# A change to a kernel

A Trainium2 kernel in raw Bass. Each change is traced through the code before it is run; then its result is given, and at the end why.

## The inputs

From the reference program:

~~~python
D_MODEL = 1024
BATCH = 1
SEQ = 256
DEPTH = 2
F32 = jnp.float32
EPS = 1e-6
N_MEM = 256
N_BRANCH = 4
MAX_POS_OFFSET = 1024
W_A = 512
W_S = 512
S5_GROUP = 16
S5_GROUPS = W_S // S5_GROUP
S5_STATE = 64
MLA_HEADS = 8
Q_LORA = 256
KV_LORA = 256
QK_NOPE = 64
QK_ROPE = 32
V_DIM = 64
ROPE_BASE = 10000.0
Q_BLOCK = 128
W_H = 512
HY_ORDER = 2
HY_EMB = 33
HY_BANDS = (HY_EMB - 1) // 2
HY_FO = 64
HY_FAST_DECAY = 0.3
HY_SLOW_DECAY = 1.5
HY_TARGET = 1e-2
N_IN_A = 3 * W_A
N_IN_S = W_S
N_IN_M = Q_LORA + KV_LORA + QK_ROPE
N_IN_H = 3 * W_H
N_IN_G = N_BRANCH * D_MODEL
N_IN = N_IN_A + N_IN_S + N_IN_M + N_IN_H + N_IN_G
IN_SPLITS = [N_IN_A, N_IN_A + N_IN_S, N_IN_A + N_IN_S + N_IN_M, N_IN_A + N_IN_S + N_IN_M + N_IN_H]
XA_HEADS = 4
XA_DH = 128
N_GROUPS = 4
EXP_PER_GROUP = 8
N_EXPERTS = N_GROUPS * EXP_PER_GROUP
TOP_K = 2
D_FF_E = 256
kernel_name = "hybrid_parallel_gated_encoder"
~~~

The reference program's inputs, by name, type and shape:

~~~text
x: float32 [1, 256, 1024]
mem: float32 [1, 256, 1024]
positions: int32 [1, 256]
mix_norm: float32 [2, 1024]
w_in: float32 [2, 1024, 8224]
gate_bias: float32 [2, 4, 1024]
conv_a: float32 [2, 3, 512]
w_out_a: float32 [2, 512, 1024]
s5_lambda_re: float32 [2, 2, 32, 64]
s5_lambda_im: float32 [2, 2, 32, 64]
s5_log_step: float32 [2, 2, 32]
s5_b_re: float32 [2, 2, 32, 64, 16]
s5_b_im: float32 [2, 2, 32, 64, 16]
s5_c_re: float32 [2, 2, 32, 16, 64]
s5_c_im: float32 [2, 2, 32, 16, 64]
s5_d: float32 [2, 512]
s5_w_glu: float32 [2, 512, 2048]
mla_q_norm: float32 [2, 256]
mla_w_q_b: float32 [2, 256, 768]
mla_kv_norm: float32 [2, 256]
mla_w_kv_b: float32 [2, 256, 1024]
mla_w_o: float32 [2, 512, 1024]
hy_conv: float32 [2, 3, 1536]
hy_f_w1: float32 [2, 33, 64]
hy_f_b1: float32 [2, 64]
hy_f_w2: float32 [2, 64, 64]
hy_f_b2: float32 [2, 64]
hy_f_w3: float32 [2, 64, 2048]
hy_f_freq: float32 [2, 64]
hy_bias: float32 [2, 2, 512]
hy_w_out: float32 [2, 512, 1024]
w_mix_out: float32 [2, 1024, 1024]
xa_norm: float32 [2, 1024]
mem_norm: float32 [1024]
xa_w_q: float32 [2, 1024, 512]
xa_w_kv: float32 [2, 1024, 1024]
xa_w_o: float32 [2, 512, 1024]
moe_norm: float32 [2, 1024]
moe_w_group: float32 [2, 1024, 4]
moe_b_group: float32 [2, 4]
moe_w_expert: float32 [2, 1024, 32]
moe_b_expert: float32 [2, 32]
moe_w_gate: float32 [2, 32, 1024, 256]
moe_w_up: float32 [2, 32, 1024, 256]
moe_w_down: float32 [2, 32, 256, 1024]
final_norm: float32 [1024]
~~~

## The kernel

This version passes the check below. Parts that the changes do not touch are left out, as marked.

~~~python
import math
from contextlib import ExitStack
import numpy as np
import concourse.bass as bass
from concourse import mybir
F32 = mybir.dt.float32
I32 = mybir.dt.int32
ALU = mybir.AluOpType
ACT = mybir.ActivationFunctionType
X_AXIS = mybir.AxisListType.X
P = 128
EPS = 1e-6
ROUND = 1.5 * 2.0 ** 23
INV_TWO_PI = 1.0 / (2.0 * math.pi)
SIN_SCALE = 6.2831845
DEPTH, D, T = 2, 1024, 256
KT = D // P
TT = T // P
W = 512
WT = W // P
STATE_TILES = 16
ALL_TILES = 2 * STATE_TILES
HEADS, NOPE, ROPE, VD = 8, 64, 32, 64
QK = NOPE + ROPE
LORA = 256
XH, XD = 4, 128
BRANCH = 4
GROUPS, PER_GROUP, FF = 4, 8, 256
EXPERTS = GROUPS * PER_GROUP
HY_EMB, HY_FO, HY_ORDER = 33, 64, 2
NFFT = 2 * T
MLA_SCALE = float(QK) ** -0.5
XA_SCALE = float(XD) ** -0.5
COL_A, COL_S = 0, 3 * W
COL_M = COL_S + W
COL_KR = COL_M + 2 * LORA
COL_H = COL_KR + ROPE
COL_G = COL_H + 3 * W
# ... lines 39 to 47 left out
SLOT, RING = 2048, 6
# ... lines 49 to 93 stand in the diff
        LAST_USE[(_n, _i)] = (_n, 2 * _i + 1)
# ... lines 95 to 97 left out
for _i in range(4):
# ... lines 99 to 101 left out
for _i in range(ALL_TILES):
    _h = 3 + _i * TILE_HALVES // ALL_TILES
    TILE_SLOTS.setdefault((IN_ORDER[9 + _h // 2], _h % 2), []).append(_i)
class Signal:
    def __init__(self, sem, per_layer, unit=1, base=0):
        self.sem, self.per_layer, self.unit, self.base, self.count = sem, per_layer, unit, base, 0
    def __call__(self, l, n):
        return self.sem, l * (self.per_layer * self.unit) + (self.base + n * self.unit)
    def rise(self):
        self.count += 1
        return self.sem, self.unit
    def last(self, l):
        return self(l, self.count)
# ... lines 115 to 122 left out
def encoder(nc, a, out):
    with ExitStack() as ctx:
        def sb(name, shape, dt=F32):
            return ctx.enter_context(nc.sbuf_tensor(name, shape, dt))
        def semaphore(name):
            return ctx.enter_context(nc.semaphore(name))
        def signal(name, per_layer, unit=1, base=0):
            return Signal(semaphore(name), per_layer, unit, base)
# ... lines 131 to 133 left out
        hT = sb("hT", [P, KT, T])
# ... lines 135 to 138 left out
        u_bwd = sb("u_bwd", [P, WT, T])
        latent = sb("latent", [P, 4, T])
        krope_raw = sb("krope_raw", [P, 2, T])
        waves_r = sb("waves_r", [P, 2, T])
        rope_t = sb("rope_t", [P, 2, 2, T])
        arena = sb("arena", [P, 8192])
# ... lines 145 to 149 left out
        dft = sb("dft", [P, TT, NFFT])
        idft = sb("idft", [P, 4, T])
        decay = sb("decay", [P, TT, W])
# ... lines 153 to 157 left out
        filter_w = sb("filter_w", [HY_FO, 3, HY_FO])
# ... lines 159 to 161 left out
        bias = sb("bias", [1, GROUPS + EXPERTS])
        rt = sb("rt", [P, 400])
        stat = sb("stat", [P, 3, HEADS, 2])
        k_scale = sb("k_scale", [P, WT])
        upto = sb("upto", [P, P])
        crowded = sb("crowded", [1, 1], I32)
        psum = ctx.enter_context(nc.psum_tensor("psum", [P, 8, 512], F32))
        eps = small[:, 0:1]
# ... lines 170 to 173 left out
        def view(buf, at, *shape):
            v = buf[:, at:at + int(np.prod(shape))]
            names = "abcd"[:len(shape)]
            if len(shape) == 1:
                return v
            return v.rearrange(f"p ({' '.join(names)}) -> p {' '.join(names)}",
                               **{n: s for n, s in zip(names, shape)})
        gate = view(gates, 0, BRANCH * KT, T)
        p_b, p_c, xin = view(pa, 0, WT, T), view(pa, WT * T, WT, T), view(pa, 2 * WT * T, WT, T + 2)
        positions = krope_raw[64:96, 0, :].bitcast(I32)
        embed = krope_raw[0:HY_EMB, 1, :]
        s5_rows = waves_r[0:ALL_TILES].rearrange("p a b -> p (a b)")[:, 0:2 * P + 2]
        s5_w = view(pa, 512, 12, P)[0:ALL_TILES]
# ... lines 187 to 193 stand in the diff
        b_blk = view(gates, 1024, 2, ALL_TILES, 2, 16)
# ... lines 195 to 209 left out
        oT = view(arena, 7168, 4, T)
# ... lines 211 to 213 left out
        k_sd = view(arena, 2560, 2, TT, W)
        seq_tok = view(arena, 4608, TT, W)
        spec = view(arena, 5632, 4, W)
        k_fb = view(pa, 0, 2, TT, W)
# ... lines 218 to 224 stand in the diff
        hid = view(arena, 1024, 2, T)
# ... lines 226 to 231 left out
        merged = hT
# ... lines 233 to 246 left out
        s5_loaded, route_loaded = signal("s5_matrices_loaded", 4, 16), signal("route_loaded", 7, 16)
# ... lines 248 to 253 left out
        vec = {n: signal("vector_" + n, k, base=2 * (n == "hid")) for n, k in VECTOR.items()}
# ... lines 255 to 260 left out
        moe_up = signal("expert_up_product", 2 * EXPERTS, base=2 * EXPERTS)
        moe_down = signal("expert_down_product", EXPERTS, base=EXPERTS)
        moe_out = signal("scattered_product", 1)
# ... lines 264 to 270 stand in the diff
            return product(l, JOB_AT[job] + 1)
        def reads(job, sig):
            freed.setdefault(job, []).append((sig, sig.count))
        def col(name, i, rows=slice(0, P)):
            return par[rows, PAR[name] + i:PAR[name] + i + 1]
        block = ctx.enter_context(nc.Block())
        def load_small(eng, l):
            for name in ("mix_norm", "gate_bias", "conv_a", "s5_d", "mla_q_norm", "mla_kv_norm", "hy_conv",
                         "hy_bias", "xa_norm", "moe_norm"):
                w = a[name][l]
                src = w.rearrange("(k p) -> k p", p=P) if len(w.shape) == 1 else w.rearrange("b (k p) -> (b k) p", p=P)
                eng.dma_start(par_rows[PAR[name]:PAR[name] + src.shape[0], l, :], src).then_inc(small_loaded, 16)
# ... lines 283 to 289 left out
        def _(sp):
            def load(l, i):
# ... lines 292 to 298 left out
                if name[:3] == "in_":
                    first = {"s": COL_S, "h": COL_H, "a": COL_A, "m": COL_M, "g": COL_G}[name[3]]
                    w, c0, k, c = "w_in", first + n * IN_COLS, KT, IN_COLS
                elif name == "filter":
                    sp.dma_start(ring[0:HY_FO, s, :], a["hy_f_w3"][l]).then_inc(*slot_loaded[s].rise())
                    return
                elif name == "glu":
                    w, c0, k, c = "s5_w_glu", (n % 2) * D + (n // 2) * 512, WT, 512
                else:
# ... lines 308 to 311 left out
                               "xa_o": ("xa_w_o", WT, 512)}[name]
# ... lines 313 to 322 stand in the diff
                             (view(arena, 2048, TT, D), a["mem"][0].rearrange("(k p) d -> p k d", p=P))):
                sp.dma_start(dst, src).then_inc(x_loaded, 16)
            sp.wait_ge(cleared, 3)
            load_small(sp, 1)
            with sp.Fori(0, DEPTH) as l:
                sp.wait_ge(moe_down.sem, l * EXPERTS + EXPERTS)
                for i, chunk in enumerate(CHUNKS):
                    if i >= RING:
                        sp.wait_ge(*done(l, LAST_USE[CHUNKS[i - RING]]))
                    load(l, i)
                sp.wait_ge(*done(l, ("xa_o", 3)))
                for j in range(TURN):
# ... lines 335 to 342 stand in the diff
                g.memset(t, 0.0).then_inc(cleared, 1)
            for dst, src in ((small[:], a["c_small"]), (swap[:], a["c_swap"]), (upto[:], a["c_upto"]), (clock[:], a["c_clock"]),
# ... lines 345 to 348 left out
                g.dma_start(dst, src).then_inc(consts_loaded, 16)
            with g.Fori(0, DEPTH) as l:
                def step(ins):
                    ins.then_inc(*pool_step.rise())
                def link(ins):
                    ins.then_inc(*pool_step.rise())
                    g.wait_ge(*pool_step.last(l))
# ... lines 356 to 386 left out
        def _(sc):
            def evacuate(l, dst, src, job, sig, func=ACT.Identity, last=True, **kw):
                sc.wait_ge(*done(l, job))
                sc.activation(dst, src, func, **kw).then_inc(*sig.rise())
                if last:
                    reads(job, sig)
# ... lines 393 to 408 left out
            def root(l, job, width, tiles=1):
                evacuate(l, rstd[:, 0:tiles, :], bank(job)[:, 0:tiles * T].rearrange("p (a t) -> p a t", a=tiles),
                         job, act["root"], ACT.Sqrt, bias=eps, scale=1.0 / width)
            def attention(l, name, heads, scale, first, o_of):
                def exps(h):
                    sc.wait_ge(*vec["max"](l, first + h + 1))
                    for q in range(TT):
                        if h >= 2:
                            sc.wait_ge(*done(l, (name + "_tr", h - 2)))
                        evacuate(l, prob[:, h % 2, q, :], bank2((name + "_sc", h))[:, q, :], (name + "_sc", h), act["exp"],
                                 ACT.Exp, last=q == TT - 1, bias=stat[:, 0, h, q:q + 1], scale=scale,
                                 accum_out=stat[:, 1, h, q:q + 1])
                def output(h):
                    dst, src = o_of(h, bank((name + "_pv", h)))
                    evacuate(l, dst, src, (name + "_pv", h), act["o"])
                exps(0)
                exps(1)
                for i in range(TT):
                    evacuate(l, v_tok[:, i, :], bank((name + "_v", i)), (name + "_v", i), act["v"])
                for h in range(heads):
                    if h >= 2:
                        sc.wait_ge(*done(l, (name + "_pv", h - 2)))
                    evacuate(l, probT[:, h % 2], bank2((name + "_tr", h)), (name + "_tr", h), act["probT"])
                    if h + 2 < heads:
                        exps(h + 2)
                    if h:
                        output(h - 1)
                output(heads - 1)
            with sc.Fori(0, DEPTH) as l:
# ... lines 438 to 472 left out
                for job in IN_ORDER[9:]:
# ... lines 474 to 483 left out
                    else:
# ... lines 485 to 495 stand in the diff
                    evacuate(l, kT[0:NOPE, 2 * i:2 * i + 2, :], bank2(("mla_k", i))[0:NOPE], ("mla_k", i), act["knope"])
                def o_mla(h, b):
# ... lines 498 to 518 stand in the diff
                root(l, ("xa_sum", 0), D)
# ... lines 520 to 527 left out
                sc.activation(r["gdiff"], r["gdiff"], ACT.Exp).then_inc(*act["rexp"].rise())
                sc.wait_ge(*vec["r12"](l, 1))
                sc.activation(r["ex"], r["ex"], ACT.Exp).then_inc(*act["rexp"].rise())
# ... lines 531 to 573 left out
        def _(v):
# ... lines 575 to 600 left out
            with v.Fori(0, DEPTH) as l:
# ... lines 602 to 605 left out
                def link(ins, *jobs):
                    step(ins, *jobs)
                    v.wait_ge(*vector_step.last(l))
                def result(name, ins, *jobs, settle=True):
                    ins.then_inc(*vec[name].rise())
                    for job in jobs:
                        reads(job, vec[name])
                    if settle:
                        v.wait_ge(*vec[name].last(l))
# ... lines 615 to 617 left out
                def norm_x(root_n, gain):
                    v.wait_ge(*act["root"](l, root_n))
# ... lines 620 to 626 stand in the diff
                    square_x(i)
# ... lines 628 to 705 left out
                    result("bu_used", v.tensor_tensor(prod[:, 1], bu[:, ::-1, :], tile2(sin), ALU.mult), settle=False)
# ... lines 707 to 727 left out
                def merge(job, b, i):
# ... lines 729 to 750 stand in the diff
                    result("lat", v.scalar_tensor_tensor(latent[:, k, :], latent[:, k, :],
# ... lines 752 to 755 left out
                step(v.tensor_tensor(one[:, 0, :], krope_raw[64:96, 0, :], cos, ALU.mult))
# ... lines 757 to 813 stand in the diff
                        step(v.tensor_tensor(spec[:, i], bank(c), k_cos[:, i], ALU.mult))
# ... lines 815 to 822 stand in the diff
                        job = (f"vi{o}", i)
                        v.wait_ge(*done(l, job))
                        for j in range(2):
# ... lines 826 to 828 left out
                            link(v.scalar_tensor_tensor(mix_t[:, j, :], bank2(job)[:, j, :], k_scale[:, ch:ch + 1],
# ... lines 830 to 841 stand in the diff
                attention("xa", XH, XA_SCALE, HEADS)
# ... lines 843 to 933 left out
        def _(pe):
# ... lines 935 to 950 left out
            pe.transpose(psum[:, 1, 0:2 * KT], ends_rows, ident[0:2 * KT, 0:2 * KT]).then_inc(start_pe, 1)
            pe.wait_ge(start_act, 3)
            pe.wait_ge(start_dve, 8)
            for k in range(KT):
                ins = pe.matmul(psum[:, 2, 0:T], ones[:], hT[:, k, :], start=k == 0, stop=k == KT - 1)
# ... lines 956 to 965 stand in the diff
                def chunk(name, n=0):
                    i = CHUNK_AT[(name, n)]
                    pe.wait_ge(*slot_loaded[i % RING](l, dmas_upto[(name, n)]))
# ... lines 969 to 986 stand in the diff
                    for k in range(KT):
# ... lines 988 to 996 left out
                def s5_in(i):
                    d, j, q = i // STATE_TILES, i % STATE_TILES // 4, i % 4
                    rows = slice(32 * q, 32 * q + 32)
# ... lines 1000 to 1005 left out
                    ins.then_inc(*s5_bu.rise())
                def s5_out(i):
                    d, j, q = i // STATE_TILES, i % STATE_TILES // 4, i % 4
                    rows = slice(32 * q, 32 * q + 32)
# ... lines 1010 to 1012 left out
                    for ri in range(2):
# ... lines 1014 to 1020 stand in the diff
                            ins = pe.matmul(b[:, q * T:(q + 1) * T], qT[0:rows, h, q * P:(q + 1) * P], kT[0:rows, h, :],
                                            start=True, stop=True)
                        finish(ins)
                    def output(h):
                        b = begin((name + "_pv", h))
                        pe.wait_ge(*act["probT"](l, first + h + 1))
                        if h == 0:
                            pe.wait_ge(*act["v"](l, v_done))
                        o = b[vd * h % P:vd * h % P + vd, 0:T]
                        for kt in range(TT):
                            ins = pe.matmul(o, v_tok[:, kt, h * vd:(h + 1) * vd], probT[:, h % 2, kt, :],
                                            start=kt == 0, stop=kt == TT - 1)
                        finish(ins)
                    scores(0)
                    scores(1)
                    values()
                    for h in range(heads):
                        b = begin((name + "_tr", h))
                        pe.wait_ge(*vec["p"](l, 2 * (first + h) + 2))
                        for kt in range(TT):
                            for q in range(TT):
                                ins = pe.transpose(b[:, kt * T + q * P:kt * T + (q + 1) * P],
                                                   prob[:, h % 2, q, kt * P:(kt + 1) * P], ident[:])
# ... lines 1044 to 1055 stand in the diff
                    ins = pe.matmul(b[:, n * ALL_TILES:(n + 1) * ALL_TILES], s5_w[:, i, :], ident[0:ALL_TILES, 0:ALL_TILES],
# ... lines 1057 to 1069 left out
                for job in IN_ORDER[9:]:
# ... lines 1071 to 1076 left out
                    else:
                        def tiles(j):
# ... lines 1079 to 1084 left out
                                    s5_out(i - 2)
# ... lines 1086 to 1099 stand in the diff
                for name, i in MLA_QK:
# ... lines 1101 to 1110 left out
                def mla_values():
# ... lines 1112 to 1116 left out
                        finish(ins)
# ... lines 1118 to 1159 stand in the diff
                        pe.wait_ge(*vec["z"](l, 2))
# ... lines 1161 to 1172 stand in the diff
                        for j in range(2):
                            for f in range(4):
# ... lines 1175 to 1190 stand in the diff
                        ins = project(b[:, j * T:(j + 1) * T], split(chunk("xa_kv", 2 * n + j), KT, 256), memT, KT, 0)
                    finish(ins)
                xa_keys(0)
# ... lines 1194 to 1200 stand in the diff
                        for h in range(XH):
# ... lines 1202 to 1207 left out
                pe.wait_ge(*act["o"](l, HEADS + XH))
# ... lines 1209 to 1326 left out
        for sig in [product, vector_step, pool_step, route_loaded, moe_out, dense_cw, dense_cw_out, s5_bu, s5_y, s5_loaded, *act.values(), *vec.values(), *gps.values()]:
# ... lines 1328 to 1347 left out
    dft = np.concatenate([cos, sin], axis=1)
# ... lines 1349 to 1354 left out
    embed = np.concatenate([t_norm[:, None], np.cos(a), -np.sin(a)], axis=-1).T
    deltas = np.abs(np.linspace(math.log(1e-2) / 1.5, math.log(1e-2) / 0.3, W))
    decay = np.exp(-t_norm.astype(f8)[:, None] * deltas)
# ... lines 1358 to 1374 left out
~~~

## The check

Each version is built for the chip and then run in the instruction-level simulator with its race detector on. The run must end, and the outputs must be finite and agree with the reference within bounds. A version can fail by a data race, a semaphore race, a deadlock, NaN or inf, wrong values, a read of memory that it has not written, or a refusal by the build. The simulator fills memory that was never written with NaN and refuses most reads of bytes that still belong to an earlier tile.

## Change 1, to the kernel above

~~~diff
--- before.py
+++ after.py
@@ -49,45 +49,52 @@
 IN_COLS = 256
 IN_ORDER = ([("in_s", 0), ("in_a", 0), ("in_s", 1)] + [("in_h", i) for i in range(6)] + [("in_k", 0)]
             + [("in_a", i) for i in range(1, 6)] + [("in_m", i) for i in range(2)] + [("in_g", i) for i in range(16)])
-CHUNKS = (IN_ORDER + [("out_a", 0), ("out_a", 1), ("mla_q", 0), ("mla_kv", 0), ("mla_o", 0), ("mla_o", 1),
-                      ("filter", 0), ("hy_out", 0), ("hy_out", 1)]
-          + [("glu", i) for i in range(4)] + [("mix", i) for i in range(4)]
+CHUNKS = (IN_ORDER + [("out_a", 0), ("out_a", 1), ("mla_q", 0), ("mla_kv", 0), ("filter", 0),
+                      ("mla_o", 0), ("mla_o", 1)]
+          + [("glu", i) for i in range(4)] + [("hy_out", 0), ("hy_out", 1)] + [("mix", i) for i in range(4)]
           + [("xa_q", i) for i in range(2)] + [("xa_kv", i) for i in range(4)] + [("xa_o", i) for i in range(2)])
 CHUNK_AT = {c: i for i, c in enumerate(CHUNKS)}
 MOE_AT = -(-len(CHUNKS) // RING) * RING
 TURN = 2
 TURNS = EXPERTS // TURN
-CAP = 112
+CAP = 96
 GROUP_TURNS = PER_GROUP // TURN
 assert 3 * TURN == RING
-def attention_jobs(name, heads):
+def attention_jobs(name, heads, between={}):
     jobs = [(name + "_sc", 0), (name + "_sc", 1), (name + "_v", 0), (name + "_v", 1)]
     for h in range(heads):
         jobs.append((name + "_tr", h))
         if h + 2 < heads:
             jobs.append((name + "_sc", h + 2))
+        jobs += between.get(h, [])
         if h:
             jobs.append((name + "_pv", h - 1))
     return jobs + [(name + "_pv", heads - 1)]
-def hyena_jobs(o):
-    return ([(f"kf{o}", i) for i in range(4)] + [(f"kn{o}", 0)] + [(f"kd{o}", i) for i in range(5)]
-            + [(f"vt{o}", i) for i in range(2)] + [(f"vd{o}", i) for i in range(4)] + [(f"vi{o}", i) for i in range(2)])
-MLA_QK = [("mla_q", 0), ("mla_q", 1), ("mla_qs", 0), ("mla_q", 2), ("mla_qs", 1), ("mla_q", 3), ("mla_qs", 2),
-          ("mla_k", 0), ("mla_qs", 3), ("mla_k", 1), ("mla_k", 2), ("mla_k", 3)]
+def jobs_of(name, *ns):
+    return [(name, n) for n in ns]
+KF_HEADS = {1 + i: [("kf0", i)] for i in range(4)}
+HYENA = (jobs_of("mla_o", 0, 1) + jobs_of("kd0", *range(5)) + jobs_of("kn0", 0) + jobs_of("mla_o", 2, 3)
+         + jobs_of("vt0", 0, 1) + jobs_of("vd0", *range(4)) + jobs_of("kf1", *range(4)) + jobs_of("glu", 0, 1)
+         + jobs_of("vi0", 0, 1) + jobs_of("glu", 2, 3) + jobs_of("vt1", 0, 1) + jobs_of("kd1", *range(5))
+         + jobs_of("kn1", 0) + jobs_of("vd1", *range(4)) + jobs_of("glu", 4, 5) + jobs_of("vi1", 0, 1)
+         + jobs_of("glu", 6, 7) + jobs_of("hy_out", *range(4)))
+MLA_QK = (jobs_of("mla_q", *range(4)) + [("mla_k", 0), ("mla_qs", 0), ("mla_k", 1), ("mla_qs", 1),
+                                         ("mla_k", 2), ("mla_qs", 2), ("mla_k", 3), ("mla_qs", 3)])
 TILE_HALVES = 44
 JOBS = ([("mix_sum", 0)] + IN_ORDER[:6]
         + [("s5_par", 0)] + IN_ORDER[6:9] + [("s5_b", i) for i in range(4)] + [("s5_c", i) for i in range(4)] + IN_ORDER[9:]
-        + [("out_a", i) for i in range(4)]
-        + [("mla_sum", 0)] + MLA_QK
-        + attention_jobs("mla", HEADS) + [("mla_o", i) for i in range(4)]
-        + [("filt", 0), ("filt", 1)] + hyena_jobs(0) + hyena_jobs(1) + [("hy_out", i) for i in range(4)]
-        + [("glu", i) for i in range(8)] + [("mix", i) for i in range(4)]
+        + [("filt", 0), ("out_a", 0), ("filt", 1), ("mla_sum", 0)] + jobs_of("out_a", 1, 2, 3) + MLA_QK
+        + attention_jobs("mla", HEADS, KF_HEADS) + HYENA + [("mix", i) for i in range(4)]
         + [("xa_k", 0), ("xa_sum", 0), ("xa_k", 1), ("xa_q", 0), ("xa_q", 1)]
         + attention_jobs("xa", XH) + [("xa_o", i) for i in range(4)]
         + [("moe_sum", 0), ("route", 0)] + [("h_tok", i) for i in range(4)] + [("rank", 0)]
         + [("gather", i) for i in range(KT)] + [("back", i) for i in range(2)] + [("cw", i) for i in range(EXPERTS // 4)])
 JOB_AT = {j: i for i, j in enumerate(JOBS)}
-JOB_BANKS, FIRST_JOB_BANK = 4, 4
+BANK, BANK_BEFORE, _last = {}, {}, {}
+for _i, _j in enumerate(JOBS):
+    BANK[_j] = 4 + _i % 4 if _i < JOB_AT[("filt", 0)] else _i % 8
+    BANK_BEFORE[_j] = _last.get(BANK[_j])
+    _last[BANK[_j]] = _j
 LAST_USE = {c: c for c in CHUNKS}
 for _n in ("out_a", "mla_o", "hy_out", "xa_o"):
     for _i in range(2):
@@ -187,7 +194,7 @@
         latent_flat = latent[:].rearrange("p a b -> p (a b)")
         par_rows = view(latent_flat, 0, DEPTH, P)
         ends_rows = latent_flat[0:2 * KT, 256:256 + P]
-        filter_h = latent[0:HY_FO]
+        filter_h = u_bwd[0:HY_FO]
         conv_t = rope_t[:].rearrange("p a b t -> p (a b) t")
         ys = u_fwd
         b_raw = view(gates, 0, 2, ALL_TILES, 16)
@@ -218,7 +225,7 @@
         k_sq = view(pa, 2048, TT, W)
         spec_t = view(pa, 2048, 2, W)
         z_hy = u_bwd
-        glu_s = view(arena, 0, 2, T)
+        glu_s = (rope_t[:, 1], view(arena, 7680, 2, T))
         mix_t = rope_t[:, 0]
         silu = view(arena, 0, 2, T)
         hid_t = view(arena, 512, 2, T)
@@ -264,7 +271,7 @@
         dense_cw, dense_cw_out = signal("dense_weight_product", EXPERTS // 2), signal("dense_weight_scalar", EXPERTS // 2)
         freed = {}
         def bank(job):
-            return psum[:, FIRST_JOB_BANK + JOB_AT[job] % JOB_BANKS, :]
+            return psum[:, BANK[job], :]
         def bank2(job):
             return bank(job).rearrange("p (a b) -> p a b", a=2)
         def done(l, job):
@@ -313,10 +320,14 @@
                     c0 = n * c
                 sp.dma_start(ring[:, s, 0:k * c].rearrange("p (k c) -> p k c", k=k),
                              a[w][l].rearrange("(k p) c -> p k c", p=P)[:, :, c0:c0 + c]).then_inc(*slot_loaded[s].rise())
-            def expert(l, e, s):
+            def expert(l, e, s, gate_free=None, down_free=None):
+                if gate_free:
+                    sp.wait_ge(*gate_free)
                 for j, w in enumerate(("moe_w_gate", "moe_w_up")):
                     sp.dma_start(ring[:, s + j, :].rearrange("p (k c) -> p k c", k=KT),
                                  a[w][l][e].rearrange("(k p) c -> p k c", p=P)).then_inc(*slot_loaded[s + j].rise())
+                if down_free:
+                    sp.wait_ge(*down_free)
                 sp.dma_start(ring[:, s + 2, :].rearrange("p (k c) -> p k c", k=2),
                              a["moe_w_down"][l][e].rearrange("(k p) c -> p k c", p=P)).then_inc(*slot_loaded[s + 2].rise())
             for dst, src in ((ident[:], a["c_ident"]), (view(arena, 0, TT, D), a["x"][0].rearrange("(k p) d -> p k d", p=P)),
@@ -335,8 +346,9 @@
                     expert(l, j, 3 * j)
                 with sp.Fori(1, TURNS) as t:
                     for j in range(TURN):
-                        sp.wait_ge(moe_down.sem, l * EXPERTS + t * TURN + (EXPERTS - TURN + j + 1))
-                        expert(l, t * TURN + j, 3 * j)
+                        expert(l, t * TURN + j, 3 * j,
+                               (moe_up.sem, l * (2 * EXPERTS) + t * (2 * TURN) + (2 * EXPERTS - 2 * TURN + 2 * j + 2)),
+                               (moe_down.sem, l * EXPERTS + t * TURN + (EXPERTS - TURN + j + 1)))
         @block.gpsimd
         def _(g):
             for t in (par_rows, phyena[:], xin):
@@ -485,11 +497,14 @@
                         for j in range(2):
                             evacuate(l, gate[:, 2 * n + j, :], bank2(job)[:, j, :], job, act["gate_raw"], last=j == 1,
                                      bias=col("gate_bias", 2 * n + j))
+                for i in range(2):
+                    sc.wait_ge(*vec["filt"](l, i + 1))
+                    sc.activation(filter_h[:, i, :], filter_h[:, 2, :], ACT.Sin, scale=SIN_SCALE).then_inc(*act["filt"].rise())
+                root(l, ("mla_sum", 0), LORA, tiles=2)
                 sc.wait_ge(*act["gate_raw"].last(l))
                 for b in range(BRANCH):
                     g = gate[:, b * KT:(b + 1) * KT, :]
                     sc.activation(g, g, ACT.Sigmoid).then_inc(*act["gate"].rise())
-                root(l, ("mla_sum", 0), LORA, tiles=2)
                 for i in range(4):
                     evacuate(l, qT[0:QK, 2 * i:2 * i + 2, :], bank2(("mla_q", i))[0:QK], ("mla_q", i), act["qcopy"])
                 for i in range(4):
@@ -498,21 +513,27 @@
                     rows = slice(VD * (h % 2), VD * (h % 2) + VD)
                     return oT[rows, h // 2, :], b[rows, 0:T]
                 attention(l, "mla", HEADS, MLA_SCALE, 0, o_mla)
-                for i in range(2):
-                    sc.wait_ge(*vec["filt"](l, i + 1))
-                    sc.activation(filter_h[:, i, :], filter_h[:, 2, :], ACT.Sin, scale=SIN_SCALE).then_inc(*act["filt"].rise())
-                for o in range(HY_ORDER):
-                    evacuate(l, k_scale[:], bank((f"kn{o}", 0))[:, 0:WT], (f"kn{o}", 0), act["k_root"], ACT.Sqrt, bias=eps)
+                sc.wait_ge(*vec["y"](l, 8))
+                sc.activation(ys[:], ys[:], ACT.Gelu_apprx_tanh).then_inc(*act["gelu"].rise())
+                def tap_spectrum(o):
                     for i, dst in enumerate((k_cos[:, 0], k_cos[:, 1], k_sin[:, 0], k_sin[:, 1])):
                         evacuate(l, dst, bank((f"kd{o}", i)), (f"kd{o}", i), act["k_dft"])
+                    evacuate(l, k_scale[:], bank((f"kn{o}", 0))[:, 0:WT], (f"kn{o}", 0), act["k_root"], ACT.Sqrt, bias=eps)
+                def signal(o):
                     for i in range(TT):
                         evacuate(l, seq_tok[:, i, :], bank((f"vt{o}", i)), (f"vt{o}", i), act["seq"])
-                sc.wait_ge(*vec["y"](l, 8))
-                sc.activation(ys[:], ys[:], ACT.Gelu_apprx_tanh).then_inc(*act["gelu"].rise())
-                for i in range(4):
-                    if i >= 1:
-                        sc.wait_ge(*vec["merge"](l, 12 + i))
-                    evacuate(l, glu_s[:], bank2(("glu", 2 * i + 1)), ("glu", 2 * i + 1), act["glu"], ACT.Sigmoid)
+                def glu(i):
+                    if i >= 2:
+                        sc.wait_ge(*vec["merge"](l, 8 + i - 1))
+                    evacuate(l, glu_s[i % 2], bank2(("glu", 2 * i + 1)), ("glu", 2 * i + 1), act["glu"], ACT.Sigmoid)
+                tap_spectrum(0)
+                signal(0)
+                glu(0)
+                glu(1)
+                signal(1)
+                tap_spectrum(1)
+                glu(2)
+                glu(3)
                 def xa_key(n):
                     evacuate(l, kT[:, 2 * n:2 * n + 2, :], bank2(("xa_k", n)), ("xa_k", n), act["xa_qk"])
                 xa_key(0)
@@ -620,7 +641,7 @@
                     link(v.reciprocal(rstd[:, 0, :], rstd[:, 0, :]))
                     for k in range(KT):
                         result("h", v.scalar_tensor_tensor(hT[:, k, :], xT[:, k, :], col(gain, k), rstd[:, 0, :],
-                                                           ALU.mult, ALU.mult))
+                                                           ALU.mult, ALU.mult), settle=k == KT - 1)
                 def add_x(job, i):
                     v.wait_ge(*done(l, job))
                     result("x", v.tensor_tensor(xT[:, 2 * i:2 * i + 2, :], xT[:, 2 * i:2 * i + 2, :], bank2(job), ALU.add), job)
@@ -729,22 +750,28 @@
                     g = gate[:, b * KT + 2 * i:b * KT + 2 * i + 2, :]
                     m = merged[:, 2 * i:2 * i + 2, :]
                     v.wait_ge(*done(l, job))
+                    v.wait_ge(*act["gate"](l, b + 1))
                     if b == 0:
                         result("merge", v.tensor_tensor(m, g, bank2(job), ALU.mult), job)
                         return
                     if b == 1:
                         v.wait_ge(*act["glu"](l, i + 1))
-                        link(v.tensor_tensor(mix_t, bank2(job), glu_s, ALU.mult), job)
+                        link(v.tensor_tensor(mix_t, bank2(job), glu_s[i % 2], ALU.mult), job)
                         link(v.tensor_tensor(mix_t, mix_t, g, ALU.mult))
                     else:
                         link(v.tensor_tensor(mix_t, g, bank2(job), ALU.mult), job)
                     result("merge", v.tensor_tensor(m, m, mix_t, ALU.add))
-                v.wait_ge(*act["gate"](l, BRANCH))
-                for i in range(4):
-                    merge(("out_a", i), 0, i)
-                v.wait_ge(*vec["merge"].last(l))
                 v.wait_ge(*act["latent"](l, 2))
                 result("square", v.tensor_tensor(oT, latent[:], latent[:], ALU.mult))
+                for i, b in enumerate(("b1", "b2")):
+                    v.wait_ge(*done(l, ("filt", i)))
+                    arg, whole = filter_h[:, 2, :], filter_h[:, 3, :]
+                    rows = slice(0, HY_FO)
+                    link(v.tensor_scalar(arg, bank(("filt", i))[rows, 0:T], col(b, 0, rows), col("freq", 0, rows),
+                                         ALU.add, ALU.mult), ("filt", i))
+                    link(v.tensor_scalar(arg, arg, INV_TWO_PI, None, ALU.mult))
+                    link(v.tensor_scalar(whole, arg, ROUND, ROUND, ALU.add, ALU.subtract))
+                    result("filt", v.tensor_tensor(arg, arg, whole, ALU.subtract))
                 v.wait_ge(*act["root"](l, 2))
                 link(v.reciprocal(rstd[:], rstd[:]))
                 for k in range(4):
@@ -757,57 +784,51 @@
                 link(v.tensor_tensor(two[:, 0, :], krope_raw[64:96, 1, :], sin, ALU.mult))
                 result("k", v.tensor_tensor(kT[64:96], tile2(one[:, 0, :], HEADS), tile2(two[:, 0, :], HEADS), ALU.add))
                 for i in range(4):
+                    merge(("out_a", i), 0, i)
                     v.wait_ge(*act["qcopy"](l, i + 1))
                     link(v.tensor_tensor(one, qT[64:96, 2 * i:2 * i + 2, :], tile2(cos), ALU.mult))
                     v.wait_ge(*done(l, ("mla_qs", i)))
                     link(v.tensor_tensor(two, bank2(("mla_qs", i))[64:96], tile2(sin), ALU.mult), ("mla_qs", i))
                     result("rope_q", v.tensor_tensor(qT[64:96, 2 * i:2 * i + 2, :], one, two, ALU.add))
-                def attention(name, heads, scale, first):
+                def attention(name, heads, scale, first, between=None):
                     def maxima(h):
                         v.wait_ge(*done(l, (name + "_sc", h)))
                         link(v.tensor_reduce(stat[:, 2, h, :], bank2((name + "_sc", h)), X_AXIS, ALU.max))
                         result("max", v.tensor_scalar(stat[:, 0, h, :], stat[:, 2, h, :], -scale, None, ALU.mult))
                     maxima(0)
+                    maxima(1)
                     for h in range(heads):
-                        if h + 1 < heads:
-                            maxima(h + 1)
                         v.wait_ge(*act["exp"](l, 2 * (first + h) + 2))
                         link(v.reciprocal(stat[:, 1, h, :], stat[:, 1, h, :]))
                         for q in range(TT):
                             result("p", v.tensor_scalar(prob[:, h % 2, q, :], prob[:, h % 2, q, :], stat[:, 1, h, q:q + 1],
-                                                        None, ALU.mult))
-                attention("mla", HEADS, MLA_SCALE, 0)
-                for i in range(4):
-                    merge(("mla_o", i), 2, i)
-                v.wait_ge(*vec["merge"].last(l))
-                for i, b in enumerate(("b1", "b2")):
-                    v.wait_ge(*done(l, ("filt", i)))
-                    arg, whole = filter_h[:, 2, :], filter_h[:, 3, :]
-                    rows = slice(0, HY_FO)
-                    link(v.tensor_scalar(arg, bank(("filt", i))[rows, 0:T], col(b, 0, rows), col("freq", 0, rows),
-                                         ALU.add, ALU.mult), ("filt", i))
-                    link(v.tensor_scalar(arg, arg, INV_TWO_PI, None, ALU.mult))
-                    link(v.tensor_scalar(whole, arg, ROUND, ROUND, ALU.add, ALU.subtract))
-                    result("filt", v.tensor_tensor(arg, arg, whole, ALU.subtract))
-                for o in range(HY_ORDER):
-                    for i in range(4):
-                        v.wait_ge(*done(l, (f"kf{o}", i)))
-                        result("k_fb", v.tensor_tensor(k_fb[:, i // 2, i % 2, :], bank((f"kf{o}", i)), decay[:, i % 2, :],
-                                                       ALU.mult), (f"kf{o}", i))
-                    v.wait_ge(*vec["k_fb"].last(l))
+                                                        None, ALU.mult), settle=q == TT - 1)
+                        if h + 2 < heads:
+                            maxima(h + 2)
+                        if between:
+                            between(h)
+                def decayed(o, i):
+                    v.wait_ge(*done(l, (f"kf{o}", i)))
+                    result("k_fb", v.tensor_tensor(k_fb[:, i // 2, i % 2, :], bank((f"kf{o}", i)), decay[:, i % 2, :],
+                                                   ALU.mult), (f"kf{o}", i))
+                attention("mla", HEADS, MLA_SCALE, 0, lambda h: decayed(0, h - 1) if h in KF_HEADS else None)
+                def even_odd_taps(o):
                     link(v.memset(k_fb[0:1, 1, 0, :], 0.0))
+                    result("k_sd", v.tensor_tensor(k_sd[:, 0], k_fb[:, 0], k_fb[:, 1], ALU.add), settle=False)
+                    result("k_sd", v.tensor_tensor(k_sd[:, 1], k_fb[:, 0], k_fb[:, 1], ALU.subtract))
+                def squared_taps():
                     step(v.tensor_tensor(k_sq, k_fb[:, 0], k_fb[:, 0], ALU.mult))
-                    link(v.tensor_tensor(k_sd[:, 0], k_fb[:, 1], k_fb[:, 1], ALU.mult))
-                    result("k_sq", v.tensor_tensor(k_sq, k_sq, k_sd[:, 0], ALU.add))
-                    result("k_sd", v.tensor_tensor(k_sd[:, 0], k_fb[:, 0], k_fb[:, 1], ALU.add))
-                    result("k_sd", v.tensor_tensor(k_sd[:, 1], k_fb[:, 0], k_fb[:, 1], ALU.subtract))
-                    v.wait_ge(*act["k_root"](l, o + 1))
-                    link(v.reciprocal(k_scale[:], k_scale[:]))
+                    link(v.tensor_tensor(seq_tok, k_fb[:, 1], k_fb[:, 1], ALU.mult))
+                    result("k_sq", v.tensor_tensor(k_sq, k_sq, seq_tok, ALU.add))
+                def tap_spectrum(o):
                     v.wait_ge(*act["k_dft"](l, 4 * o + 4))
                     link(v.tensor_copy(k_nyq, k_cos[:, 0]))
                     v.wait_ge(*done(l, (f"kd{o}", 4)))
                     step(v.tensor_copy(k_nyq[0:1], bank((f"kd{o}", 4))[0:1]), (f"kd{o}", 4))
                     link(v.memset(k_sin[0:1, 0, :], 0.0))
+                    v.wait_ge(*act["k_root"](l, o + 1))
+                    link(v.reciprocal(k_scale[:], k_scale[:]))
+                def spectrum(o):
                     for i in range(2):
                         c, s = (f"vd{o}", 2 * i), (f"vd{o}", 2 * i + 1)
                         v.wait_ge(*done(l, s))
@@ -815,8 +836,9 @@
                         step(v.tensor_tensor(spec[:, 2 + i], bank(c), k_sin[:, i], ALU.mult), c)
                         step(v.tensor_tensor(spec_t[:, 0], bank(s), k_sin[:, i], ALU.mult))
                         link(v.tensor_tensor(spec_t[:, 1], bank(s), k_nyq if i == 0 else k_cos[:, 1], ALU.mult), s)
-                        result("spec", v.tensor_tensor(spec[:, i], spec[:, i], spec_t[:, 0], ALU.subtract))
+                        result("spec", v.tensor_tensor(spec[:, i], spec[:, i], spec_t[:, 0], ALU.subtract), settle=False)
                         result("spec", v.tensor_tensor(spec[:, 2 + i], spec[:, 2 + i], spec_t[:, 1], ALU.add))
+                def convolved(o):
                     if o == 0:
                         v.wait_ge(*gps["hyena"](l, 1))
                     for i in range(2):
@@ -830,12 +852,29 @@
                                                         mix_t[:, j, :], ALU.mult, ALU.add), *([job] * j))
                         xg = phyena[:, WT * (o + 1) + 2 * i:WT * (o + 1) + 2 * i + 2, 1:T + 1]
                         result("z", v.tensor_tensor(z_hy[:, 2 * i:2 * i + 2, :], xg, mix_t, ALU.mult))
-                    v.wait_ge(*vec["z"].last(l))
+                v.wait_ge(*done(l, ("mla_pv", HEADS - 1)))
+                even_odd_taps(0)
+                merge(("mla_o", 0), 2, 0)
+                squared_taps()
+                merge(("mla_o", 1), 2, 1)
+                tap_spectrum(0)
+                merge(("mla_o", 2), 2, 2)
+                merge(("mla_o", 3), 2, 3)
+                spectrum(0)
+                for i in range(4):
+                    decayed(1, i)
+                convolved(0)
+                even_odd_taps(1)
+                merge(("glu", 0), 1, 0)
+                squared_taps()
+                merge(("glu", 2), 1, 1)
+                tap_spectrum(1)
+                spectrum(1)
+                merge(("glu", 4), 1, 2)
+                convolved(1)
+                merge(("glu", 6), 1, 3)
                 for i in range(4):
                     merge(("hy_out", i), 3, i)
-                v.wait_ge(*vec["merge"].last(l))
-                for i in range(4):
-                    merge(("glu", 2 * i), 1, i)
                 for i in range(4):
                     add_x(("mix", i), i)
                 norm_x(3, "xa_norm")
@@ -956,10 +995,11 @@
             ins.then_inc(start_pe, 1)
             with pe.Fori(0, DEPTH) as l:
                 def begin(job):
-                    i = JOB_AT[job]
-                    if i >= JOB_BANKS:
-                        for sig, n in freed[JOBS[i - JOB_BANKS]]:
+                    if BANK_BEFORE[job]:
+                        for sig, n in freed[BANK_BEFORE[job]]:
                             pe.wait_ge(*sig(l, n))
+                    elif BANK[job] < 4:
+                        pe.wait_ge(*(vec["bu_used"](l, ALL_TILES) if BANK[job] < 2 else vec["y"](l, 8)))
                     return bank(job)
                 def finish(ins):
                     ins.then_inc(*product.rise())
@@ -969,18 +1009,18 @@
                     return ring[:, i % RING, :]
                 def split(slot, k, c):
                     return slot[:, 0:k * c].rearrange("p (k c) -> p k c", k=k)
-                def project(out, w, rhs, nk, c0, m=P, h_from=None):
+                def project(out, w, rhs, nk, c0, m=P, tile_ready=None):
                     for k in range(nk):
-                        if h_from is not None:
-                            pe.wait_ge(*vec["h"](l, h_from + k + 1))
+                        if tile_ready:
+                            pe.wait_ge(*tile_ready(k))
                         ins = pe.matmul(out, w[:, k, c0:c0 + m], rhs[:, k, :], start=k == 0, stop=k == nk - 1)
                     return ins
-                def pair(job, w, rhs, nk, c0, h_from=None, between=None):
+                def pair(job, w, rhs, nk, c0, tile_ready=None, between=None):
                     b = begin(job)
                     for j in range(2):
                         if between:
                             between(j)
-                        ins = project(b[:, j * T:(j + 1) * T], w, rhs, nk, c0 + j * P, h_from=None if j else h_from)
+                        ins = project(b[:, j * T:(j + 1) * T], w, rhs, nk, c0 + j * P, tile_ready=None if j else tile_ready)
                     finish(ins)
                 def total_x(job, squares):
                     b = begin(job)
@@ -1014,7 +1054,7 @@
                         ins = pe.matmul(psum[rows, 2 + i // 4 % 2, 0:T], cT[:, ri * 2 * WT + d * WT + j, rows], xs[:, i % 2, ri, :],
                                         start=ri == 0, stop=ri == 1)
                     ins.then_inc(*s5_y.rise())
-                def attention(name, heads, rows, first, vd, v_done, values):
+                def attention(name, heads, rows, first, vd, v_done, values, between=None):
                     def scores(h):
                         b = begin((name + "_sc", h))
                         for q in range(TT):
@@ -1044,12 +1084,15 @@
                         finish(ins)
                         if h + 2 < heads:
                             scores(h + 2)
+                        if between:
+                            between(h)
                         if h:
                             output(h - 1)
                     output(heads - 1)
                 total_x(("mix_sum", 0), 0)
                 for job in IN_ORDER[:6]:
-                    pair(job, split(chunk(*job), KT, IN_COLS), hT, KT, 0, h_from=0 if job == IN_ORDER[0] else None)
+                    pair(job, split(chunk(*job), KT, IN_COLS), hT, KT, 0,
+                         tile_ready=(lambda k: vec["h"](l, k + 1)) if job == IN_ORDER[0] else None)
                 b = begin(("s5_par", 0))
                 pe.wait_ge(*vec["s5_rows"](l, 1))
                 for n, i in enumerate((3, 5, 2, 4)):
@@ -1086,14 +1129,28 @@
                         pair(job, split(slot, KT, IN_COLS), hT, KT, 0, between=tiles)
                 s5_out(ALL_TILES - 2)
                 s5_out(ALL_TILES - 1)
+                def filter_layer(i):
+                    b = begin(("filt", i))
+                    if i == 0:
+                        ins = pe.matmul(b[:, 0:T], filter_w[0:HY_EMB, 0:2, :].rearrange("p a b -> p (a b)"), embed, start=True, stop=True)
+                    else:
+                        pe.wait_ge(*act["filt"](l, 1))
+                        ins = pe.matmul(b[:, 0:T], filter_w[:, 1:3, :].rearrange("p a b -> p (a b)"), filter_h[:, 0, :], start=True, stop=True)
+                    finish(ins)
+                def conv_out(i):
+                    pair(("out_a", i), split(chunk("out_a", i // 2), WT, 512), p_b, WT, (i % 2) * 256)
+                pe.wait_ge(*route_loaded(l, 7))
+                filter_layer(0)
                 pe.wait_ge(*gps["a"](l, 1))
-                for i in range(4):
-                    pair(("out_a", i), split(chunk("out_a", i // 2), WT, 512), p_b, WT, (i % 2) * 256)
+                conv_out(0)
+                filter_layer(1)
                 b = begin(("mla_sum", 0))
                 pe.wait_ge(*vec["square"](l, 5))
                 for k in range(4):
                     ins = pe.matmul(b[:, k // 2 * T:(k // 2 + 1) * T], ones[:], oT[:, k, :], start=k % 2 == 0, stop=k % 2 == 1)
                 finish(ins)
+                for i in range(1, 4):
+                    conv_out(i)
                 pe.wait_ge(*vec["lat"](l, 4))
                 wq, wkv = split(chunk("mla_q"), 2, HEADS * QK), split(chunk("mla_kv"), 2, HEADS * (NOPE + VD))
                 c_q, c_kv = latent[:, 0:2, :], latent[:, 2:4, :]
@@ -1118,42 +1175,38 @@
                 pe.wait_ge(*act["knope"](l, 4))
                 pe.wait_ge(*act["qcopy"](l, 4))
                 pe.wait_ge(*vec["rope_q"](l, 4))
-                attention("mla", HEADS, QK, 0, VD, 2, mla_values)
+                w3 = chunk("filter")
+                def filter_taps(o, i):
+                    b = begin((f"kf{o}", i))
+                    c = (2 * o + i // 2) * W
+                    finish(pe.matmul(b, filter_h[:, 1, (i % 2) * P:(i % 2 + 1) * P], w3[0:HY_FO, c:c + W], start=True, stop=True))
+                def mla_between(h):
+                    if h in KF_HEADS:
+                        if h == 1:
+                            pe.wait_ge(*act["filt"](l, 2))
+                        filter_taps(0, h - 1)
+                attention("mla", HEADS, QK, 0, VD, 2, mla_values, mla_between)
                 pe.wait_ge(*act["o"](l, HEADS))
-                for i in range(4):
-                    pair(("mla_o", i), split(chunk("mla_o", i // 2), WT, 512), oT, WT, (i % 2) * 256)
-                pe.wait_ge(*route_loaded(l, 7))
-                for i in range(2):
-                    b = begin(("filt", i))
-                    if i == 0:
-                        ins = pe.matmul(b[:, 0:T], filter_w[0:HY_EMB, 0:2, :].rearrange("p a b -> p (a b)"), embed, start=True, stop=True)
-                    else:
-                        pe.wait_ge(*act["filt"](l, 1))
-                        ins = pe.matmul(b[:, 0:T], filter_w[:, 1:3, :].rearrange("p a b -> p (a b)"), filter_h[:, 0, :], start=True, stop=True)
+                def dft_of(job, f, src):
+                    b = begin(job)
+                    for t in range(TT):
+                        ins = pe.matmul(b, dft[:, t, f * P:(f + 1) * P], src(t), start=t == 0, stop=t == TT - 1)
                     finish(ins)
-                pe.wait_ge(*act["filt"](l, 2))
-                w3 = chunk("filter")
-                for o in range(HY_ORDER):
-                    for i in range(4):
-                        b = begin((f"kf{o}", i))
-                        c = (2 * o + i // 2) * W
-                        finish(pe.matmul(b, filter_h[:, 1, (i % 2) * P:(i % 2 + 1) * P], w3[0:HY_FO, c:c + W], start=True, stop=True))
+                def tap_spectrum(o):
+                    pe.wait_ge(*vec["k_sd"](l, 2 * o + 2))
+                    for i, (f, sd) in enumerate(((0, 0), (1, 0), (2, 1), (3, 1))):
+                        dft_of((f"kd{o}", i), f, lambda t: k_sd[:, sd, t, :])
+                    b = begin((f"kd{o}", 4))
+                    for t in range(TT):
+                        ins = pe.matmul(b[0:1, :], dft[:, t, T:T + 1], k_sd[:, 0, t, :], start=t == 0, stop=t == TT - 1)
+                    finish(ins)
                     b = begin((f"kn{o}", 0))
                     pe.wait_ge(*vec["k_sq"](l, o + 1))
                     for ch in range(WT):
                         for t in range(TT):
                             ins = pe.matmul(b[:, ch:ch + 1], k_sq[:, t, ch * P:(ch + 1) * P], ones[:, 0:1], start=t == 0, stop=t == TT - 1)
                     finish(ins)
-                    pe.wait_ge(*vec["k_sd"](l, 2 * o + 2))
-                    for i, (f, sd) in enumerate(((0, 0), (1, 0), (2, 1), (3, 1))):
-                        b = begin((f"kd{o}", i))
-                        for t in range(TT):
-                            ins = pe.matmul(b, dft[:, t, f * P:(f + 1) * P], k_sd[:, sd, t, :], start=t == 0, stop=t == TT - 1)
-                        finish(ins)
-                    b = begin((f"kd{o}", 4))
-                    for t in range(TT):
-                        ins = pe.matmul(b[0:1, :], dft[:, t, T:T + 1], k_sd[:, 0, t, :], start=t == 0, stop=t == TT - 1)
-                    finish(ins)
+                def turn_signal(o):
                     if o == 0:
                         pe.wait_ge(*gps["hyena"](l, 1))
                     else:
@@ -1161,12 +1214,11 @@
                     for t in range(TT):
                         src = phyena[:, 0:WT, 1:T + 1] if o == 0 else z_hy[:]
                         turn((f"vt{o}", t), [src[:, j, t * P:(t + 1) * P] for j in range(WT)])
+                def signal_spectrum(o):
                     pe.wait_ge(*act["seq"](l, 2 * o + 2))
                     for i, f in enumerate((0, 2, 1, 3)):
-                        b = begin((f"vd{o}", i))
-                        for t in range(TT):
-                            ins = pe.matmul(b, dft[:, t, f * P:(f + 1) * P], seq_tok[:, t, :], start=t == 0, stop=t == TT - 1)
-                        finish(ins)
+                        dft_of((f"vd{o}", i), f, lambda t: seq_tok[:, t, :])
+                def back_in_time(o):
                     pe.wait_ge(*vec["spec"](l, 4 * o + 4))
                     for i in range(2):
                         b = begin((f"vi{o}", i))
@@ -1175,16 +1227,36 @@
                                 c = (2 * i + j) * P
                                 ins = pe.matmul(b[:, j * T:(j + 1) * T], spec[:, f, c:c + P], idft[:, f, :], start=f == 0, stop=f == 3)
                         finish(ins)
-                pe.wait_ge(*vec["z"](l, 4))
-                for i in range(4):
-                    pair(("hy_out", i), split(chunk("hy_out", i // 2), WT, 512), z_hy, WT, (i % 2) * 256)
-                pe.wait_ge(*act["gelu"](l, 1))
-                for i in range(4):
+                def glu(i):
                     for g in range(2):
                         pair(("glu", 2 * i + g), split(chunk("glu", 2 * (i // 2) + g), WT, 512), ys, WT, (i % 2) * 256)
-                pe.wait_ge(*vec["merge"](l, 16))
-                for i in range(4):
-                    pair(("mix", i), split(chunk("mix", i), KT, 256), merged, KT, 0)
+                def mla_out(i):
+                    pair(("mla_o", i), split(chunk("mla_o", i // 2), WT, 512), oT, WT, (i % 2) * 256)
+                mla_out(0)
+                mla_out(1)
+                tap_spectrum(0)
+                mla_out(2)
+                mla_out(3)
+                turn_signal(0)
+                signal_spectrum(0)
+                for i in range(4):
+                    filter_taps(1, i)
+                pe.wait_ge(*act["gelu"](l, 1))
+                glu(0)
+                back_in_time(0)
+                glu(1)
+                turn_signal(1)
+                tap_spectrum(1)
+                signal_spectrum(1)
+                glu(2)
+                back_in_time(1)
+                glu(3)
+                pe.wait_ge(*vec["z"](l, 4))
+                for i in range(4):
+                    pair(("hy_out", i), split(chunk("hy_out", i // 2), WT, 512), z_hy, WT, (i % 2) * 256)
+                for i in range(4):
+                    pair(("mix", i), split(chunk("mix", i), KT, 256), merged, KT, 0,
+                         tile_ready=None if i else lambda k: vec["merge"](l, 12 + k // 2 + 1))
                 def xa_keys(n):
                     b = begin(("xa_k", n))
                     for j in range(2):
@@ -1194,7 +1266,8 @@
                 total_x(("xa_sum", 0), 5)
                 xa_keys(1)
                 for n in range(2):
-                    pair(("xa_q", n), split(chunk("xa_q", n), KT, 256), hT, KT, 0, h_from=None if n else KT)
+                    pair(("xa_q", n), split(chunk("xa_q", n), KT, 256), hT, KT, 0,
+                         tile_ready=None if n else lambda k: vec["h"](l, KT + k + 1))
                 def xa_values():
                     for t in range(TT):
                         b = begin(("xa_v", t))
~~~

### Trace

1. The hunks, in the diff's order.
 - Job tables: CHUNKS reordered, `CAP` 112 to 96, `HYENA` interleaves Hyena, MLA output and GLU jobs, `BANK` gives all 8 PSUM banks from `("filt", 0)` on.
 - `filter_h` moves from `latent` to `u_bwd`. `glu_s` becomes two buffers, in `rope_t[:, 1]` and at arena 7680.
 - `bank()` reads `BANK`. `expert` gains two separate waits.
 - ScalarE: filter sines early, `tap_spectrum`/`signal`/`glu` in a new order.
 - VectorE: filter arguments early, fewer settles, `squared_taps` uses `seq_tok` as scratch, new order of Hyena and merges.
 - TensorE: `begin` uses `BANK_BEFORE`, `tile_ready` replaces `h_from`, same interleaving.

2. Bank reuse. From `filt` on, each job takes bank `_i % 8`, so its predecessor is the job 8 places before, save for the first few, which take the older 4-bank jobs or the `elif` branch. A first user of banks 0 to 1 waits `vec["bu_used"](l, ALL_TILES)`, and of banks 2 to 3 `vec["y"](l, 8)`. Those cover the S5 banks (`psum[rows, 2 + i // 4 % 2, ...]` is banks 2 and 3). This closes for a layer's first trip.

3. Is there a cycle through banks in HYENA? The run begins mla_o0, mla_o1, kd0 0..4, kn0, mla_o2, mla_o3, vt0 0..1, vd0 0..3, kf1 0..3, glu0, glu1, vi0 0..1, glu2, glu3, vt1 0..1, kd1 0..4, kn1.
 - mla_o2 waits for mla_o0, freed by the merge that VectorE does before `squared_taps`.
 - vd0_2 waits for kd0_4, freed in VectorE's `tap_spectrum(0)`, which needs kd0 and kn0 only.
 - glu0 waits for vd0_0, freed in `spectrum(0)`.
 - kd1_0 waits for glu0, freed in `merge(("glu", 0), 1, 0)`, which needs glu0, glu1 and `act["glu"]` 1.
 - kd1_4 waits for glu2, freed in the merge after `squared_taps`, whose act wait is `glu` 2, done before `signal(1)`.
 - vi1_0 waits for kd1_4, freed in `tap_spectrum(1)`.
 Each predecessor is freed by work that does not need its successor, so no hang appears here.

4. `glu_s`. Slot i % 2 is rewritten at i = 2 after `vec["merge"](l, 9)`. Merges count out_a 4, mla_o 4, then glu0 is the ninth, and at i = 3 glu2 is the tenth. `glu_s[1]` at arena 7680 to 8191 overlays `oT` tiles 2 and 3 (7168 + 512). ScalarE writes it after job glu3, which TensorE runs after `mla_out(3)`, the last reader of `oT`. The order holds through `done`.

5. The taps. `k_fb` at pa 0 to 2047 overlays `p_b`. `decayed(0, i)` waits for kf0, which TensorE issues after out_a; the Trainium skill's TensorE page says matmuls complete in program order, so the out_a reads are over. `k_sd` at arena 2560 is written after `done(l, ("mla_pv", HEADS - 1))`, so the attention's products are past. The PSUM evacuation of the last head writes `oT` only, away from 2560 to 5631.

6. `seq_tok`, arena 4608 to 5631, has a new writer:
 `link(v.tensor_tensor(seq_tok, k_fb[:, 1], k_fb[:, 1], ALU.mult))`
 `result("k_sq", v.tensor_tensor(k_sq, k_sq, seq_tok, ALU.add))`
 The other writer is ScalarE's `evacuate(l, seq_tok[:, i, :], bank((f"vt{o}", i)), ..., act["seq"])`. Question: what orders the two in each round?
 Round 0: ScalarE calls `tap_spectrum(0)` first. That evacuates kn0, and TensorE starts kn0 after `pe.wait_ge(*vec["k_sq"](l, o + 1))`, value 1. So VectorE's use of `seq_tok` is finished before `signal(0)`. This round closes.

7. Round 1 runs in another order. ScalarE has `glu(0)`, `glu(1)`, `signal(1)`, `tap_spectrum(1)`. The evacuation of kn1, the one that depended on `k_sq`, now comes after `signal(1)`. TensorE likewise has `turn_signal(1)` before `tap_spectrum(1)`.
 The waits ahead of `signal(1)` are:
 - its own `done(l, ("vt1", i))`;
 - vt1 on TensorE, after `vec["z"](l, 2)`, reached by the end of `convolved(0)`;
 - the bank: numbering kf1_0 as 0, glu0 is 4, vi0_0 is 6, glu2 is 8, vt1_0 is 10 and vt1_1 is 11, so their predecessors are kf1_2 and kf1_3, freed in `decayed(1, i)` before `convolved(0)`;
 - `glu(0)` and `glu(1)` on ScalarE, which have no merge wait since i < 2.
 None names `k_sq` 2 or `k_sd` 4.

8. On VectorE after z reaches 2: `even_odd_taps(1)`, `merge(("glu", 0), 1, 0)`, then `squared_taps()`. Its printed waits are those of the merge (glu0 done, gate 2, `act["glu"]` 1) and its own links. None names `act["seq"]` 3 or 4. So from z = 2 on, VectorE writes 4608 to 5631 and reads it back, while TensorE transposes z and ScalarE writes vt1_0 and vt1_1 to the same bytes. Could a wait inside `step` or `link` order them? `link` waits on `vector_step` alone, VectorE's own counter, which gives no order against ScalarE. The engines are independent and meet only through semaphores, as the Trainium skill's architecture overview says. The write pair is unordered.

9. What follows if it happens: a late square would leave k_fb squares in the signal for `signal_spectrum(1)`, and an early vt1 would spoil `k_sq` for the scale. The detector needs only the missing order.

10. Remaining places. `k_sq` and `spec_t` share pa 2048: `spectrum(1)` follows `k_root` 2, after kn1's read. `k_cos` is rewritten by kd1 after `k_sd` 4, after `spectrum(0)`. The `mix` tile waits, 12 + k // 2 + 1, give 13 to 16, the hy_out merges that come last. The expert's gate wait on `moe_up` at t = 1, j = 0, l = 0 is 64 + 4 - 4 + 2 = 66, which is the base 64 plus expert 0's two products. The handling behind `CAP` is left out and is not judged.

11. Forecast: the steps up to 6 close. The fault met is the round 1 pair on `seq_tok`, VectorE's scratch square against ScalarE's evacuation of vt1, with no semaphore between them on any schedule. A detector that follows semaphores should report it as a data race before values are compared.

Verdict before the run: it fails with a data race (chance of passing: 6 in 100).

### Result

The version deadlocked.

~~~text
DeadlockException: Deadlock detected!
simulate(): machine quiescent with 7 timeline(s) still parked — deadlock:
  Core 0: DVE waits for PE, PE waits for DVE.
  The program has branches, so an instruction said to be still to come may never run.
  Core 0: DVE is stuck at I-3682 (TensorTensor, kernel.py:791): product (Sem119) is 55 and must be >= 56. PE I-5201 (Matmult, kernel.py:1030) adds 1 on each pass of its loop, and PE is stuck in that loop at I-6324; 191 more instructions would add to it.
  Core 0: PE is stuck at I-6324 (EventSemaphore, just before kernel.py:1161): vector_merge (Sem166) is 1 and must be >= 2. DVE I-3668 (TensorTensor, kernel.py:755) adds 1 on each pass of its loop, and DVE is stuck in that loop at I-3682; 15 more instructions would add to it.
  Core 0: SP is stuck at I-8389 (FusedRegOps, just before kernel.py:321): product (Sem119) is 55 and must be >= 62. PE I-5201 (Matmult, kernel.py:1030) adds 1 on each pass of its loop, and PE is stuck in that loop at I-6324; 191 more instructions would add to it.
  Core 0: ACT is stuck at I-1386 (Activation, kernel.py:402): product (Sem119) is 55 and must be >= 57. PE I-5201 (Matmult, kernel.py:1030) adds 1 on each pass of its loop, and PE is stuck in that loop at I-6324; 191 more instructions would add to it.
  Core 0: PL is stuck at I-8402 (FusedRegOps, just before kernel.py:370): vector_h (Sem157) is 8 and must be >= 32. DVE I-2223 (TensorScalarPtr, kernel.py:643) adds 1 on each pass of its loop, and DVE is stuck in that loop at I-3682; 23 more instructions would add to it.
~~~

## Trying a fix

The message has DVE at line 791 waiting for product 56, which is mla_qs 0 (job 55), while PE before line 1161 waits for vector_merge 2. By `_i % 8`, job 55 shares bank 7 with job 47, out_a 1, freed by merge 2. The added `merge(("out_a", i), 0, i)` in the rope loop puts that merge after the read of mla_qs 0: a cycle. Step 3 checked only HYENA. The same slip recurs: mla_k 1 needs merge 3 and mla_qs 1 merge 4. All four merges must precede the loop; they need only out_a and gate 1. Splitting the loop keeps the eight banks. Hidden behind it stands step 8's unordered pair on `seq_tok`; `signal(1)` must wait for `k_sq` 2.

~~~diff
--- before.py
+++ after.py
@@ -521,4 +521,5 @@
                     evacuate(l, k_scale[:], bank((f"kn{o}", 0))[:, 0:WT], (f"kn{o}", 0), act["k_root"], ACT.Sqrt, bias=eps)
                 def signal(o):
+                    sc.wait_ge(*vec["k_sq"](l, o + 1))
                     for i in range(TT):
                         evacuate(l, seq_tok[:, i, :], bank((f"vt{o}", i)), (f"vt{o}", i), act["seq"])
@@ -786,4 +787,5 @@
                 for i in range(4):
                     merge(("out_a", i), 0, i)
+                for i in range(4):
                     v.wait_ge(*act["qcopy"](l, i + 1))
                     link(v.tensor_tensor(one, qT[64:96, 2 * i:2 * i + 2, :], tile2(cos), ALU.mult))
~~~

PE can issue out_a 1 to 3 before any mla_qs, so merges 1 to 4 finish and free the banks of jobs 55 to 57; merge counts stay the same. The new ScalarE wait needs only glu 0, glu 1 and their merge, all reachable before `signal(1)`, so it should close no cycle. Risk remains in the later left-out overlays of the arena and in the expert part with `CAP` 96, neither of which the stopped run reached. Chance of passing: 77 in 100.

The patched version passed the check.

The run confirms that the two added pieces together remove the deadlock; the patched version was not run on a chip. It tested neither alone, and no run reported the `seq_tok` pair. "All four merges must precede the loop" is false: 3 and 4 could stand in trip 1, ahead of its wait for mla_qs 1. The ScalarE wait also needs `convolved(0)` and `even_odd_taps(1)`. Given up: the interleaving of merges with rope, and vt1's evacuation beside the squares.

## Why change 1 failed

The rule is the code's own: `begin` waits on `freed[BANK_BEFORE[job]]`, so an engine that frees a bank's earlier job must do so before it waits for the later one, or for any job that TensorE issues after that one. Before the change, all four out_a merges stood ahead of the rope loop, so every bank was free in time.

A chip would hang too: the waits cannot be satisfied, a cause that the Trainium skill's hang page names. Not run.

The trace in hindsight. No step visited the rope loop. Step 1 left out the new `MLA_QK` order and reduced `merge(("out_a", i), 0, i)` to "new order of Hyena and merges". Step 2 stated the rule of 8 places and closed with "This closes for a layer's first trip", assuming without a count that predecessors were freed. Step 3 tested only `HYENA`; its counts there hold. Numbering `JOBS` up to the MLA jobs would have shown the cycle.

Step 11, "The fault met is the round 1 pair", is false as to which fault comes first: the run stops before the MLA attention. Its "the steps up to 6 close" is false too, because step 2 does not close. The unordered `seq_tok` pair of steps 6 to 8 does follow from the printed lines, but the failing run never reached it, so no run reported it. The patched version orders it by the wait for `k_sq`.

To carry over. When a change reorders jobs over rotating PSUM banks, or moves the reads that free them, number the jobs. For each job that a consumer waits for, and each job that TensorE issues before it, check that the bank predecessor is freed without needing that wait to end: earlier in the consumer's own order, or by another engine that does not depend on it.
